# A change to a kernel

A Trainium2 kernel in raw Bass. Each change is traced through the code before it is run; then its result is given, and at the end why.

## The inputs

From the reference program:

~~~python
D_MODEL = 1024
BATCH = 1
SEQ = 256
DEPTH = 2
GRID_W = 64
CTX_LEN = 256
N_MIXERS = 4
N_MOD = 9
BLOCK_Q = 128
ROPE_BASE = 10000.0
EPS = 1e-6
NEG_INF = -1e30
D_FF = 2816
GQA_HEADS = 16
GQA_KV_HEADS = 4
GQA_HEAD_DIM = 64
GQA_WINDOW = 128
DIFF_HEADS = 8
DIFF_HEAD_DIM = 64
HGRN_HEADS = 8
HGRN_KEY_DIM = 128
HGRN_VAL_DIM = D_MODEL // HGRN_HEADS
HGRN_CHUNK = 64
MLA_HEADS = 16
MLA_Q_LORA = 256
MLA_KV_LORA = 256
MLA_NOPE = 64
MLA_ROPE = 32
MLA_V_DIM = 64
RET_HEADS = 4
RET_DK = 128
RET_DV = 128
RET_CHUNK = 128
RET_THETA = 10000.0
DIL_HEADS = 8
DIL_DH = 64
DIL_PATTERNS = ((128, 1), (512, 4), (2048, 16))
DIL_BLOCK = 128
ROPE_THETA = 500000.0
ROT_DIM = DIL_DH // 4
GLA_HEADS = 4
GLA_DK = (D_MODEL // 2) // GLA_HEADS
GLA_DV = D_MODEL // GLA_HEADS
GLA_LOWRANK = 16
GLA_TAU = 16.0
GLA_CHUNK = 64
FFN_HIDDEN = 2816
EVEN_IN = sum(EVEN_SIZES)
EVEN_MIX = RET_HEADS * RET_DV + DIL_HEADS * DIL_DH
GLA_IN = sum(GLA_SIZES)
GLA_MIX = GLA_HEADS * GLA_DV
def setup_inputs(seed=0):
    out = dict(first_inputs(seed))
    for name, value in second_inputs(seed + 1).items():
        if name != "x":
            out[name + "_2"] = value
    return out
def setup_inputs(seed=0):
    import zlib
    import numpy as np
    out = dict(_drawn_inputs(seed))
    spreads = {}
    factors = {'gqa_sinks': 8.0, 'diff_subln_w': 2.794, 'gla_b_a_2': 2.782}
    for name, (base, spread) in spreads.items():
        noise = np.random.default_rng([zlib.crc32(name.encode()), seed]).standard_normal(out[name].shape)
        drawn = base * np.exp(spread * noise) if base else spread * noise
        out[name] = jnp.asarray(drawn.astype(out[name].dtype))
    for name, factor in factors.items():
        out[name] = (out[name] * factor).astype(out[name].dtype)
    return out
~~~

## The kernel

This version passes the check below. Parts that the changes do not touch are left out, as marked.

~~~python
import math
from contextlib import ExitStack
import numpy as np
import concourse.bass as bass
from concourse import mybir
F32 = mybir.dt.float32
F32R = mybir.dt.float32r
U32 = mybir.dt.uint32
ACTF = mybir.ActivationFunctionType
ALU = mybir.AluOpType
AX = mybir.AxisListType
P = 128
S = 256
D = 1024
DT = D // P
# ... lines 16 to 22 left out
H_GQA, KV_GQA, HD = 16, 4, 64
# ... lines 24 to 27 left out
ADA_FIRST = 20
# ... lines 29 to 38 left out
def rope_angles(kind):
    pos = np.arange(S, dtype=np.float32)
    if kind == "axial":
        inv = (10000.0 ** (-np.arange(0, 32, 2, dtype=np.float32) / 32)).astype(np.float32)
        row, col = np.floor(pos / 64), pos % 64
# ... lines 44 to 85 left out
COLS = {"norm_w": 48, "final_norm_w": 8, "ada_b": 144, "pre2": 16, "mix2": 16, "post2": 16, "final2": 8,
        "subln": 1, "sinks": 16}
COL_AT = dict(zip(COLS, np.cumsum([0] + list(COLS.values()))[:-1].tolist()))
N_COLS = sum(COLS.values())
class Gemm:
    def __init__(self, kind, iters, k, t, src, rhs=None, ready=None, dst=None, gate=None, hid0=0, i0=0, ada=None, scale=None):
        self.scale = scale
# ... lines 93 to 98 stand in the diff
        self.order = [("w", b) for b in range(4)]
        self.down = kind == "res" and k == FT
        if self.down:
            self.order = [("w", b) for b in range(12)]
        self.n = len(self.order)
        self.p0 = self.e0 = self.r0 = self.a0 = 0
        self.norm = None
# ... lines 106 to 108 left out
def build(nc, A):
    ctx = ExitStack()
    with ctx:
        def sem(name):
            return ctx.enter_context(nc.semaphore(name))
        def sb(name, shape, dt=F32, stack=ctx):
            return stack.enter_context(nc.sbuf_tensor(name, shape, dt))
        xT = sb("xT", [P, DT, 2 * S])
        XH = sb("XH", [P, DT, 2 * S], F32R)
        XL = sb("XL", [P, DT, 2 * S], F32R)
        raw = sb("raw", [P, 4, DT, P])
        WH = sb("WH", [P, 4, DT, P], F32R)
        WL = sb("WL", [P, 4, DT, P], F32R)
        mods = sb("mods", [P, 2 * ADA_TILES, 2])
        scaleA = sb("scaleA", [P, 2, 3, DT, 2])
        gates = sb("gates", [P, 2, 3, DT, 2])
        halves = sb("halves", [P, 2, DT])
        cols = sb("cols", [P, N_COLS])
        csil = sb("csil", [P, DT, 2])
        c_all = sb("c_all", [P, 2, D])
        a_rows = sb("a_rows", [P, 2, D])
        a_prod = sb("a_prod", [P, D], mybir.dt.bfloat16)
        a_acc = sb("a_acc", [P, 4, 2])
        f_acc = sb("f_acc", [P, 12, 2])
        ones_d = sb("ones_d", [P, P])
        ones_e = sb("ones_e", [P, P])
        ones_1 = sb("ones_1", [P, P])
        ident = sb("ident", [P, P])
        sq = sb("sq", [P, 2, 2 * S])
        rstd = sb("rstd", [P, 2 * S])
        tn = sb("tn", [P, 2, 2 * S])
# ... lines 140 to 145 stand in the diff
            stack = ExitStack()
            got = [sb(n, s, d, stack) for n, s, d in specs]
            stack.close()
            return got
# ... lines 150 to 179 left out
        psum = ctx.enter_context(nc.psum_tensor("bank", [P, 8, 512], F32))
        bank = [psum[:, i, :] for i in range(8)]
# ... lines 182 to 197 left out
        piece_done = sem("piece_done")
        act_bank = sem("act_bank")
        dve_bank = sem("dve_bank")
        res_done = sem("res_done")
        hid_high = sem("hid_high")
        hid_low = sem("hid_low")
# ... lines 204 to 210 stand in the diff
        sg_ready = sem("sg_ready")
        dve_self = sem("dve_self")
        act_self = sem("act_self")
        tables = sem("tables")
# ... lines 215 to 218 left out
        gemms = []
        state = {"p0": 0, "e0": 0, "r0": 0, "norms": 0, "hid": 0, "split": 0, "mul": 0, "diag": 0, "spread": 0, "scaled": 0, "a0": ADA_FIRST // 4}
        steps = []
        def add(g):
            g.s0 = state["scaled"]
            if g.kind == "up" and g.scale:
                state["scaled"] += g.iters
            g.p0, g.e0, g.r0, g.a0 = state["p0"], state["e0"], state["r0"], state["a0"]
            state["p0"] += g.n * g.iters
            if g.kind == "res":
                state["r0"] += 4 * g.iters
            else:
                state["e0"] += g.iters
            if g.ada is not None:
                state["a0"] += g.iters
            gemms.append(g)
            steps.append(("gemm", g))
            return g
        def x_in(k, t):
            return XH[:, k, 0:t], XL[:, k, 0:t]
        def x_scaled(k, t):
# ... lines 240 to 258 stand in the diff
            return n
# ... lines 260 to 267 stand in the diff
        def ffn(n, t, gate, wg, wu, wd, ada=((KH, None),)):
            ready, hid0, i0 = (lambda k: (n_low, n["h0"] + k + 1)), state["hid"], 0
            for iters, tile in ada:
                def src(i, kind, b, i0=i0):
                    return at((wg, wu)[b % 2], i * 2 + (2 * i0 + b // 2))
                add(Gemm("up", iters, DT, t, src, x_scaled if n["defer"] else x_in, ready, hid0=hid0, i0=i0, ada=tile,
                         scale=n if n["defer"] else None))
# ... lines 275 to 277 left out
            add(Gemm("res", 2, FT, t, lambda i, _, b: at(f"{wd}{b % 3}", i * 4 + b // 3),
                     hid_in, lambda k: (hid_low, hid0 + k + 3), gate=gate, scale=n if n["defer"] else None))
            state["hid"] += FT
            steps.append(("ffn_end", None))
        def proj(n, w, iters, t, dst, col0=0, groups=None, side=None):
            src = (lambda i, _, b: at(w, i * 4 + (col0 // P + b))) if groups is None else (
                lambda i, _, b: at(w, groups[i] * 4 + col0 // P + b))
            g = add(Gemm("proj", iters, DT, t, src,
                            x_scaled if n["defer"] else x_in, lambda k: (n_low, n["h0"] + k + 1), dst=dst,
                            scale=n if n["defer"] else None))
# ... lines 288 to 339 left out
        last = (2 * ADA_TILES - A2) // 4
        in_ffn = [[(KH, ADA_FIRST)], [((ADA_TILES - A1) // 4, A1), (KH - (ADA_TILES - A1) // 4, ADA_TILES)],
                  [(last, A2), (KH - last, None)]]
        for l in range(2):
# ... lines 344 to 346 left out
                mixer(0, ada_norm(0, 1, 2 * S), [("gqa_w_in", 3, 2 * S, g_proj, 0, [2, 0, 1], GQA_SIDE)], "gqa_w_out", 2 * S, gate1(0, 1))
            else:
                mixer(1, ada_norm(1, 1, 2 * S), [("diff_w_in", 2, S, d_q, 0), ("diff_w_in", 4, 2 * S, d_kv, 1024, [2, 3, 0, 1], DIFF_SIDE)],
                      "diff_w_out", S, gate1(1, 1))
# ... lines 351 to 360 stand in the diff
            else:
                mixer(3, n, [("gla_w_in_2", 6, S, a_proj, 0, None, GLA_SIDE)], "gla_w_out_2", S, gate2(1))
            n = plain_norm("post2", l)
            ffn(n, S, gate2(0), f"ffn_post_w_gate_2{l}", f"ffn_post_w_up_2{l}", f"ffn_post_w_down_2{l}")
        plain_norm("final2", 0, "out")
# ... lines 366 to 369 left out
        following = {id(g): nxt for g, nxt in zip(gemms, gemms[1:] + [None])}
# ... lines 371 to 446 left out
        rs = {n: sem("ret_" + n) for n in ("sq", "og", "var", "root", "on", "high", "silu", "vc")}
# ... lines 448 to 473 left out
        def _(sp):
            sp.dma_start(c_all[:, :, :], A["c_all"]).then_inc(call_loaded, 16)
            for c in range(8):
# ... lines 477 to 479 left out
                if c == 3:
                    for j in range(3):
                        sp.dma_start(raw[:, j, :, :], gemms[0].src(0, "w", j)).then_inc(raw_ready[j], 16)
# ... lines 483 to 501 left out
        def _(pool):
            pool.dma_start(cols[:, :], A["cols"]).then_inc(in_loaded, 16)
            pool.dma_start(csil[:, :, :], A["c_cols"]).then_inc(in_loaded, 16)
            pool.dma_start(ident[:, :], A["ident"]).then_inc(in_loaded, 16)
            pool.dma_start(xT[:, :, :], A["xT"].rearrange("(k p) n -> p k n", p=P)).then_inc(x_loaded, 16)
# ... lines 507 to 526 left out
            def ada_load(g):
                if g is gemms[0]:
                    pool.wait_ge(f_rows, 2)
                for t in range(g.ada - ADA_FIRST, g.ada - ADA_FIRST + 4 * g.iters):
                    if t > 1:
# ... lines 532 to 538 stand in the diff
                        pool.wait_ge(sq_sum, DT * n["i"])
                    else:
                        pool.wait_ge(sq_sum, DT * n["i"] + k)
                    nc.gpsimd.tensor_tensor(sq[:, 0, 0:t], sq[:, 0, 0:t], sq[:, 1, 0:t], ALU.add).then_inc(sq_sum, 2 if k == 1 else 1)
            for kind, what in steps:
                if kind == "gemm" and what.norm:
                    gather_squares(what.norm)
# ... lines 546 to 554 left out
        def _(pe):
# ... lines 556 to 593 left out
            def fresh_pieces(g, group):
                for k in range(DT):
# ... lines 596 to 604 left out
                    if k == 3 and g.scale and gathered[0] is g.scale:
                        gathered_sum(g.scale)
                        gathered[0] = None
            gathered = [None]
            def square_sum(n, k):
                pe.wait_ge(sq_ready, DT * n["i"] + k + 1)
                nc.tensor.matmul(bank[6][:, 0:n["t"]], ones_d[:, :], sq[:, k % 2, 0:n["t"]],
                                 start=k == 0, stop=k == DT - 1).then_inc(sq_sum, 1)
            def gathered_sum(n):
                pe.wait_ge(sq_sum, DT * n["i"] + DT - 1)
                nc.tensor.matmul(bank[6][:, 0:n["t"]], ones_d[:, :], sq[:, 0, 0:n["t"]], start=True, stop=False)
                pe.wait_ge(sq_ready, DT * n["i"] + DT)
                nc.tensor.matmul(bank[6][:, 0:n["t"]], ones_d[:, :], sq[:, 1, 0:n["t"]],
                                 start=False, stop=True).then_inc(sq_sum, 1)
            def token_sums(n):
                pe.wait_ge(sq_sum, DT * n["i"] + DT - 1)
                for c in range(n["blocks"]):
                    nc.tensor.matmul(bank[6][:, c:c + 1], sq[:, 0, c * P:(c + 1) * P], ones_d[:, 0:1], start=c == 0, stop=False)
                pe.wait_ge(sq_ready, DT * n["i"] + DT)
# ... lines 624 to 630 stand in the diff
                    last = nc.tensor.matmul(bank[6][:, c * P:(c + 1) * P], ones_1[:, :], sq[:, 0, c * P:(c + 1) * P], start=True, stop=True)
                last.then_inc(n_spread, 1)
            def keep_running(count):
                for _ in range(count):
                    nc.tensor.matmul(bank[7][:, 0:P], ident[:, :], ident[:, :], start=True, stop=True)
            def gemm(g):
# ... lines 637 to 650 left out
                else:
                    with pe.Fori(1, g.iters) as i:
                        turn(i, False)
                if g.norm:
# ... lines 655 to 666 stand in the diff
                    rope_turn(m, n)
                elif what == "v":
                    blocks, _ = v_groups(m)[n]
                    if m == 2:
# ... lines 671 to 681 left out
                    for j, blk in enumerate(blocks):
# ... lines 683 to 701 left out
            def rope_turn(m, n):
# ... lines 703 to 707 left out
                    free_seven()
                    seven["rope"] += 1
                elif n >= 2:
                    pe.wait_ge(rot_read[m], n - 1)
# ... lines 712 to 718 stand in the diff
                        first_chunks(k // 2, k // 2 + 2)
                    square_sum(n, k)
                if n["i"] == 0:
                    first_chunks(4, 8)
# ... lines 723 to 897 left out
            def ret_var(h):
                pe.wait_ge(rs["sq"], h + 1)
# ... lines 900 to 903 left out
                nc.tensor.matmul(bank[6 + h % 2][:, 0:S], ones_e[:, :], sq[:, h % 2, 0:S], start=True, stop=True).then_inc(rs["var"], 1)
# ... lines 905 to 948 left out
            def gla_state_products(h):
# ... lines 950 to 958 left out
                for n in range(3):
                    b0 = (n % 2) * 64
                    nc.tensor.matmul(gla_kv(h, n), a_kn[b0:b0 + 64, n // 2, h * P:(h + 1) * P],
                                     a_vn[b0:b0 + 64, n // 2, h * 256:(h + 1) * 256], start=True, stop=True).then_inc(gs["kv"], 1)
            def gla_out(h):
                pe.wait_ge(gs["sm"], h + 1)
                pe.wait_ge(gs["st"], 3 * h + 3)
                if h >= 2:
                    pe.wait_ge(gs["sq"], h - 1)
# ... lines 968 to 979 left out
            def gla_var(h):
                pe.wait_ge(gs["sq"], h + 1)
# ... lines 982 to 1008 left out
        def _(act):
            count = [0]
            def link(ins):
                count[0] += 1
                ins.then_inc(act_self, 1)
                act.wait_ge(act_self, count[0])
# ... lines 1015 to 1019 left out
            def high(g, i, j):
# ... lines 1021 to 1024 left out
                nc.scalar.activation(WH[:, b, 0:g.depth(j), :], raw[:, b, 0:g.depth(j), :], ACTF.Copy).then_inc(h_done, 1)
            def body(g, i, after):
                q = i * g.n + g.p0
                t = g.t
                for j, (kind, b) in enumerate(g.order):
# ... lines 1030 to 1035 left out
                    if g.kind == "proj" and b % 2 == 0 and not g.scale:
                        act.wait_ge(piece_done, q + (j + 1))
                        nc.scalar.activation(g.dst[:, bass.ds(tile_of(g, i, b), 1), 0:t], bank[b][:, 0:t].rearrange("p (o n) -> p o n", o=1),
                                             ACTF.Copy).then_inc(act_bank, 1)
# ... lines 1040 to 1053 left out
            def side(g, what, n):
                m = g.mix
                if what == "v":
                    act.wait_ge(v_turned[m], n + 1)
                    nc.scalar.activation(v_groups(m)[n][1], v_bank(m, n).rearrange("p (g n) -> p g n", g=4),
                                         ACTF.Copy).then_inc(v_stored[m], 1)
                elif what == "swap":
                    act.wait_ge(kswap, n + 1)
                    nc.scalar.activation(g_ks[:, n, :], bank[6 + n], ACTF.Copy).then_inc(kswap_stored, 1)
                elif what == "softplus":
                    act.wait_ge(gs["znabs"], 2)
                    link(nc.scalar.activation(a_la[:, :, :], a_la[:, :, :], ACTF.Exp))
                    nc.scalar.activation(a_la[:, :, :], a_la[:, :, :], ACTF.Ln, bias=ones_1[:, 0:1]).then_inc(gs["ln"], 1)
# ... lines 1067 to 1069 left out
                elif what == "en":
                    act.wait_ge(gs["bd"], 1)
                    nc.scalar.activation(a_el[:, :, :], a_el[:, :, :], ACTF.Exp).then_inc(gs["el"], 1)
                    nc.scalar.activation(a_en[:, :, :], a_b[:, :, :], ACTF.Exp, scale=-1.0).then_inc(gs["eb"], 1)
                elif what == "kturn":
                    for t in range(2):
                        act.wait_ge(gs["kturn"], t + 1)
                        nc.scalar.activation(a_kn[:, t, :], bank[4 + t][:, :], ACTF.Copy).then_inc(gs["kstore"], 1)
# ... lines 1078 to 1091 left out
            def scaled_high(n, k):
                act.wait_ge(res_done, x_ready(n, k))
                nc.scalar.activation(XH[:, k, S:2 * S], xT[:, k, 0:S], ACTF.Copy, scale=n["weight"](k, 0)).then_inc(n_high, 1)
            def square(n, k):
# ... lines 1096 to 1102 stand in the diff
                nc.scalar.activation(HH[:, bass.ds(f, 1), 0:g.t], hf[:, half:half + 1, 0:g.t], ACTF.Copy).then_inc(hid_high, 1)
            def gemm(g):
                if g.kind == "up":
                    act.wait_ge(arena_free, turn[0])
# ... lines 1107 to 1116 left out
                        body(g, i, (g, i + 1))
                nxt = following[id(g)]
                if g.norm:
                    nc.scalar.activation(root_seed[:, :], eps[:, :], ACTF.Sqrt)
# ... lines 1121 to 1126 stand in the diff
                    if k == 0 and n["i"] > 0:
                        act.wait_ge(n_mul, n["mul0"])
                    if k >= 2 or n["i"] > 0:
# ... lines 1130 to 1136 stand in the diff
                if n["i"] == 0:
                    for b in range(3):
                        high(gemms[0], 0, b)
                    for h in range(2):
                        act.wait_ge(f_rows, h + 1)
                        nc.scalar.activation(sg[0:2, h, :], bank[7 - 2 * h][0:2, :], ACTF.Copy).then_inc(f_copied, 1)
                for k in range(DT):
                    act.wait_ge(n_mul, n["mul0"] + k + 1)
                    if n["shift"]:
                        for half in range(t // S):
                            cs = slice(half * S, half * S + S)
                            last = nc.scalar.activation(XH[:, k, cs], tn[:, k % 2, cs], ACTF.Identity, bias=n["shift"](k, half))
                    else:
                        last = nc.scalar.activation(XH[:, k, 0:t], tn[:, k % 2, 0:t], ACTF.Copy)
                    last.then_inc(n_high, 1)
                    if n["i"] == 0 and k == 3:
                        high(gemms[0], 0, 3)
            def dil_step(n):
                if 1 <= n <= len(L_JOBS):
# ... lines 1156 to 1159 left out
                    nc.scalar.activation(l_pt[:, s % 2, :], bank[5][:, 0:S], ACTF.Copy).then_inc(l_sem["pt"], 1)
                if n < len(L_JOBS):
                    act.wait_ge(l_sem["nm"], n + 1)
                    nc.scalar.activation(l_s[:, n % 4, :], l_s[:, n % 4, :], ACTF.Exp, bias=l_small[:, n, 0:1], scale=HD ** -0.5,
                                         accum_out=l_small[:, n, 2:3]).then_inc(l_sem["exp"], 1)
                o = dil_pair(n - 3)
                if o is not None:
                    act.wait_ge(l_sem["o_turned"], o + 1)
                    nc.scalar.activation(XH[:, 4 + o, 0:S], bank[7][:, 0:S], ACTF.Copy).then_inc(l_sem["o_high"], 1)
# ... lines 1169 to 1173 left out
            def mix0():
                n = len(G_JOBS)
                for s in range(n + 4):
                    if s >= 6 and s % 3 == 0:
                        pair_high((s - 6) // 3)
                    if 2 <= s < n + 2:
# ... lines 1180 to 1182 left out
                        nc.scalar.activation(g_pt[:, s % 2, :, :], psum[:, 4:6, :], ACTF.Copy).then_inc(g_sem["pt"], 1)
                    if s < n:
# ... lines 1185 to 1191 left out
                        for m in range(2):
                            for c in range(parts):
                                i = m * parts + c
                                last = nc.scalar.activation(p[:, m, c, :], logits[:, m, c, :], ACTF.Exp, bias=nm[:, i:i + 1],
                                                            scale=HD ** -0.5, accum_out=g_sum[:, s % 2, i:i + 1])
# ... lines 1197 to 1200 left out
            def pair_high(p):
                act.wait_ge(g_sem["o_done"], 3 * p + 3)
                nc.scalar.activation(XH[:, p, :], bank[6 + p % 2], ACTF.Copy).then_inc(g_sem["x_high"], 1)
            def mix1():
                n = len(D_JOBS)
                for s in range(n + 5):
                    if 2 <= s < n + 2:
# ... lines 1208 to 1210 left out
                        nc.scalar.activation(d_pt[:, s % 2, :], bank[4 + s % 2], ACTF.Copy).then_inc(d_sem["pt"], 1)
                    if s < n:
# ... lines 1213 to 1215 left out
                        for m in range(2):
                            last = nc.scalar.activation(d_p[:, s % 2, m, :], bank[2 * (s % 2) + m], ACTF.Exp, bias=d_small[:, s, m:m + 1],
                                                        scale=HD ** -0.5, accum_out=d_small[:, s, 2 + m:3 + m])
# ... lines 1219 to 1221 left out
                    if s >= 5:
# ... lines 1223 to 1227 left out
                        nc.scalar.activation(sq[:, (i // 4) % 2, (i % 4) * P:(i % 4 + 1) * P], d_o[:, t, h * P:(h + 1) * P],
                                             ACTF.Square, accum_out=d_ss[:, t * 8 + h:t * 8 + h + 1]).then_inc(d_sem["squared"], 1)
                act.wait_ge(d_sem["squared"], n)
                nc.scalar.activation(d_ss[:, :], d_ss[:, :], ACTF.Sqrt, scale=1.0 / P, bias=eps[:, 0:1]).then_inc(dif_root, 1)
                for i in range(4):
                    act.wait_ge(dif_turned, i + 1)
                    nc.scalar.activation(XH[:, 2 * i:2 * i + 2, 0:S], bank[i][:, :].rearrange("p (e n) -> p e n", e=2), ACTF.Copy,
                                         scale=d_lw[:, 0:1]).then_inc(dif_high, 1)
            def mix2():
# ... lines 1237 to 1239 left out
                for s in range(1, H_RET + 3):
                    if s <= H_RET:
# ... lines 1242 to 1245 left out
                        nc.scalar.activation(sq[:, h % 2, 0:S], bank[2 + h % 2][:, 0:S], ACTF.Square).then_inc(rs["sq"], 1)
                    if s == 1:
                        dil_step(18)
                    if 2 <= s <= H_RET + 1:
# ... lines 1250 to 1253 left out
                        nc.scalar.activation(tn[:, h % 2, 0:S], bank[6 + h % 2][:, 0:S], ACTF.Sqrt, bias=eps[:, 0:1]).then_inc(rs["root"], 1)
                    if s >= 3:
                        h = s - 3
                        act.wait_ge(rs["on"], h + 1)
                        nc.scalar.activation(XH[:, h, 0:S], r_o[:, h, :], ACTF.Copy).then_inc(rs["high"], 1)
            def mix3():
                gla_silu(3)
                nc.scalar.activation(root_seed[:, :], eps[:, :], ACTF.Sqrt)
                for s in range(1, H_GLA + 3):
                    if s <= H_GLA:
# ... lines 1264 to 1267 left out
                        nc.scalar.activation(sq[:, h % 2, :], bank[4 + h % 2], ACTF.Square).then_inc(gs["sq"], 1)
                    if 2 <= s <= H_GLA + 1:
# ... lines 1270 to 1273 left out
                        nc.scalar.activation(tn[:, h % 2, 0:S], bank[6 + h % 2][:, 0:S], ACTF.Sqrt, bias=eps[:, 0:1]).then_inc(gs["root"], 1)
                    if s >= 3:
                        h = s - 3
                        act.wait_ge(gs["on"], h + 1)
                        nc.scalar.activation(XH[:, 2 * h:2 * h + 2, 0:S], a_o[:, 2 * h:2 * h + 2, :], ACTF.Copy).then_inc(gs["high"], 1)
# ... lines 1279 to 1290 left out
            act.wait_ge(n_mul, state["mul"])
            act.dma_start(A["out"].rearrange("(k p) n -> p k n", p=P), xT[:, :, 0:S]).then_inc(out_done, 16)
            act.wait_ge(out_done, 16)
        @block.vector
        def _(dve):
            count = [0]
            def link(ins):
                count[0] += 1
                ins.then_inc(dve_self, 1)
                dve.wait_ge(dve_self, count[0])
# ... lines 1301 to 1306 left out
            nc.vector.memset(eps[:, :], EPS).then_inc(hid_low, 2)
# ... lines 1308 to 1329 left out
            def first_keep(c0, n):
                dve.wait_ge(f_dot, 2 * (c0 + n))
                bias = cols[:, ab + 8 + c0:ab + 8 + c0 + n].rearrange("p (n o) -> p n o", o=1).to_broadcast([P, n, 2])
                nc.vector.tensor_tensor(mods[:, 8 + c0:8 + c0 + n, :], f_acc[:, c0:c0 + n, :], bias, ALU.add).then_inc(ada_out, n // 4)
            def first():
# ... lines 1335 to 1337 left out
                dve.wait_ge(n_root, 1)
# ... lines 1339 to 1350 left out
                bias = cols[:, ab:ab + 8].rearrange("p (n o) -> p n o", o=1).to_broadcast([P, 8, 2])
# ... lines 1352 to 1358 left out
            def ada_dot(g, i, b):
                dve.wait_ge(ada_in[b % 2], i * 32 + ((g.ada - ADA_FIRST) // 2 + b // 2 + 1) * 16)
                if b == 0:
                    dve.wait_ge(ada_out, i + g.a0)
# ... lines 1363 to 1366 left out
            def ada_keep(g, i):
                tile = i * 4 + g.ada
                dve.wait_ge(ada_sum, i * 8 + (2 * (g.ada - ADA_FIRST) + 10))
                bias = cols[:, bass.ds(tile + ab, 4)].rearrange("p (n o) -> p n o", o=1).to_broadcast([P, 4, 2])
                nc.vector.tensor_tensor(mods[:, bass.ds(tile, 4), :], a_acc[:, :, :], bias, ALU.add).then_inc(ada_out, 1)
            def derive(t0, t1):
                dve.wait_ge(ada_out, t1 // 4)
                for l in range(2):
                    for n in range(3):
# ... lines 1376 to 1381 left out
                        if t0 < m0 + 3 * DT <= t1:
                            link(nc.vector.tensor_scalar(gates[:, l, n], mods[:, m0 + 2 * DT:m0 + 3 * DT, :],
# ... lines 1384 to 1386 left out
            def body(g, i, after):
                q, t = i * g.n + g.p0, g.t
                for j, (kind, b) in enumerate(g.order):
                    if g.kind == "up":
                        half = b // 2
                        if b % 2 == 0 and g.scale:
                            dve.wait_ge(piece_done, q + (j + 1))
                            nc.vector.tensor_tensor(sg[:, half, S:S + t], bank[b][:, 0:t], rstd[:, 0:t], ALU.mult).then_inc(act_bank, 1)
                        if b % 2:
                            dve.wait_ge(piece_done, q + (j + 1))
                            if g.scale:
# ... lines 1398 to 1402 left out
                    if g.kind == "proj" and g.scale:
                        dve.wait_ge(piece_done, q + (j + 1))
                        nc.vector.tensor_tensor(g.dst[:, bass.ds(tile_of(g, i, b), 1), 0:t].rearrange("p o n -> p (o n)"), bank[b][:, 0:t],
                                                rstd[:, 0:t], ALU.mult).then_inc(dve_bank if b % 2 else act_bank, 1)
                    elif g.kind == "proj" and b % 2:
                        dve.wait_ge(piece_done, q + (j + 1))
                        nc.vector.tensor_copy(g.dst[:, bass.ds(tile_of(g, i, b), 1), 0:t],
                                              bank[b][:, 0:t].rearrange("p (o n) -> p o n", o=1)).then_inc(dve_bank, 1)
                    if g.kind == "res" and (b % 3 == 2 or not g.down):
# ... lines 1412 to 1417 stand in the diff
                        for half in range(t // S):
                            cs = slice(half * S, half * S + S)
                            x = xT[:, bass.ds(d, 1), cs]
                            last = nc.vector.scalar_tensor_tensor(
                                out=x, in0=src[:, cs].rearrange("p (o n) -> p o n", o=1), scalar=g.gate(d, half), in1=x,
                                op0=ALU.mult, op1=ALU.add)
                        last.then_inc(res_done, 1)
                        if g.norm and g.norm["defer"]:
                            scaled_low(g.norm, res_tile(g, i, b))
# ... lines 1427 to 1434 left out
                    for what, n in g.side.get((i, j), []) if g.side else []:
# ... lines 1436 to 1443 left out
                        elif what == "lam_in":
                            lam_in()
                        elif what == "lam_out":
                            lam_out()
                if g.ada is not None:
                    ada_keep(g, i)
            def scaled_low(n, k):
                dve.wait_ge(n_high, n["h0"] + k + 1)
                nc.vector.scalar_tensor_tensor(out=XL[:, k, S:2 * S], in0=xT[:, k, 0:S], scalar=n["weight"](k, 0),
                                               in1=XH[:, k, S:2 * S].bitcast(F32), op0=ALU.mult, op1=ALU.subtract).then_inc(n_low, 1)
            def hidden_low(g, i, half):
                f = i * 2 + (2 * g.i0 + half)
                dve.wait_ge(hid_high, g.hid0 + f + 1)
                nc.vector.tensor_tensor(HL[:, bass.ds(f, 1), 0:g.t], hf[:, half:half + 1, 0:g.t],
                                        HH[:, bass.ds(f, 1), 0:g.t].bitcast(F32), ALU.subtract).then_inc(hid_low, 1)
            def gemm(g):
                if g is gemms[0]:
# ... lines 1461 to 1468 left out
                    with dve.Fori(0, g.iters - 1) as i:
                        body(g, i, (g, i + 1))
                nxt = following[id(g)]
# ... lines 1472 to 1492 stand in the diff
                    for half in range(t // S):
# ... lines 1494 to 1500 stand in the diff
                    if n["shift"]:
                        for half in range(t // S):
                            cs = slice(half * S, half * S + S)
                            last = nc.vector.scalar_tensor_tensor(
                                out=XL[:, k, cs], in0=tn[:, k % 2, cs], scalar=n["shift"](k, half),
                                in1=XH[:, k, cs].bitcast(F32), op0=ALU.add, op1=ALU.subtract)
                    else:
                        last = nc.vector.tensor_tensor(XL[:, k, 0:t], tn[:, k % 2, 0:t], XH[:, k, 0:t].bitcast(F32), ALU.subtract)
                    last.then_inc(n_low, 1)
                if n["mode"] != "split":
# ... lines 1511 to 1514 left out
                for k in range(DT):
# ... lines 1516 to 1518 left out
                    if n["i"] == 0 and k == 3:
                        low(gemms[0], 0, 3)
            def dil_step(n):
                if n < len(L_JOBS):
# ... lines 1523 to 1526 left out
                    link(nc.vector.tensor_tensor_reduce(out=l_s[:, n % 4, :], in0=bank[4][:, 0:S], in1=r_dmask[:, L_JOBS[n][1], :], scale=1.0,
                                                        scalar=-3e38, op0=ALU.add, op1=ALU.max, accum_out=sm[:, 6:7]))
                    nc.vector.tensor_scalar(sm[:, 0:1], sm[:, 6:7], -HD ** -0.5, None, ALU.mult).then_inc(l_sem["nm"], 1)
                if 1 <= n <= len(L_JOBS):
                    sm = l_small[:, n - 1, :]
                    dve.wait_ge(l_sem["exp"], n)
                    nc.vector.reciprocal(sm[:, 6:7], sm[:, 2:3]).then_inc(l_sem["rec"], 1)
# ... lines 1534 to 1597 left out
            def gqa_pair_low(p):
                dve.wait_ge(g_sem["x_high"], p + 1)
                nc.vector.tensor_tensor(XL[:, p, :], bank[6 + p % 2], XH[:, p, :].bitcast(F32), ALU.subtract).then_inc(mix_out[0], 1)
# ... lines 1601 to 1643 left out
            def mix1():
# ... lines 1645 to 1660 left out
                for i in range(4):
                    dve.wait_ge(dif_high, i + 1)
                    nc.vector.scalar_tensor_tensor(
                        out=XL[:, 2 * i:2 * i + 2, 0:S], in0=bank[i][:, :].rearrange("p (e n) -> p e n", e=2), scalar=d_lw[:, 0:1],
                        in1=XH[:, 2 * i:2 * i + 2, 0:S].bitcast(F32), op0=ALU.mult, op1=ALU.subtract).then_inc(mix_out[1], 2)
# ... lines 1666 to 1670 left out
            def mix2():
# ... lines 1672 to 1674 left out
                for s in range(1, H_RET + 3):
                    if s <= H_RET:
                        h = s - 1
                        dve.wait_ge(rs["sq"], h + 1)
# ... lines 1679 to 1690 left out
                    if s >= 3:
                        h = s - 3
                        dve.wait_ge(rs["high"], h + 1)
                        nc.vector.tensor_tensor(XL[:, h, 0:S], r_o[:, h, :], XH[:, h, 0:S].bitcast(F32), ALU.subtract).then_inc(mix_out[2], 1)
# ... lines 1695 to 1698 left out
            def gla_lowc(_):
                dve.wait_ge(gs["low"], 1)
                nc.vector.tensor_tensor(a_low[:, :], bank[4][0:GLA_R, 0:S], rstd[0:GLA_R, 0:S], ALU.mult).then_inc(gs["lowc"], 1)
# ... lines 1702 to 1741 left out
            def mix3():
                for s in range(H_GLA + 3):
# ... lines 1744 to 1759 left out
                    if 1 <= s <= H_GLA:
                        h = s - 1
                        dve.wait_ge(gs["sq"], h + 1)
# ... lines 1763 to 1772 left out
                    if s >= 3:
                        h = s - 3
                        dve.wait_ge(gs["high"], h + 1)
                        nc.vector.tensor_tensor(XL[:, 2 * h:2 * h + 2, 0:S], a_o[:, 2 * h:2 * h + 2, :],
                                                XH[:, 2 * h:2 * h + 2, 0:S].bitcast(F32), ALU.subtract).then_inc(mix_out[3], 2)
# ... lines 1778 to 1799 left out
def kernel(**inputs):
    import concourse.bacc as bacc
    from concourse.bass_utils import run_bass_kernel_spmd as run
    def col(a):
# ... lines 1804 to 1821 left out
    both = np.stack([np.asarray(inputs["c"]).reshape(-1), np.asarray(inputs["c_ctx"]).reshape(-1)])
# ... lines 1823 to 1840 left out
~~~

## The check

Each version is built for the chip and then run in the instruction-level simulator with its race detector on. The run must end, and the outputs must be finite and agree with the reference within bounds. A version can fail by a data race, a semaphore race, a deadlock, NaN or inf, wrong values, a read of memory that it has not written, or a refusal by the build. The simulator fills memory that was never written with NaN and refuses most reads of bytes that still belong to an earlier tile.

## Change 1, to the kernel above

~~~diff
--- before.py
+++ after.py
@@ -93,6 +93,7 @@
         self.side = {}
         self.tiles_at = None
         self.mix = None
+        self.renorm = None
         self.kind, self.iters, self.k, self.t, self.src, self.rhs, self.ready = kind, iters, k, t, src, rhs, ready
         self.dst, self.gate, self.hid0, self.i0 = dst, gate, hid0, i0
         self.ada = ada
@@ -140,6 +141,7 @@
         sg = sb("sg", [P, 2, 2 * S])
         hf = tn
         eps = sb("eps", [P, 1])
+        joint_w = sb("joint_w", [P, DT])
         token = sb("token", [P, 16])
         root_seed = sb("root_seed", [P, 1])
         def arena(*specs):
@@ -204,7 +206,7 @@
         sq_ready = sem("sq_ready")
         sq_sum = sem("sq_sum")
         n_root = sem("n_root")
-        n_diag, n_spread = sem("n_diag"), sem("n_spread")
+        n_diag, n_spread, n_both = sem("n_diag"), sem("n_spread"), sem("n_both")
         n_mul = sem("n_mul")
         n_high = sem("n_high")
         n_low = sem("n_low")
@@ -240,19 +242,21 @@
             return XH[:, k, S:S + t], XL[:, k, S:S + t]
         def hid_in(k, t):
             return HH[:, k, 0:t], HL[:, k, 0:t]
-        def norm(t, weight, shift=None, mode="split"):
+        def norm(t, weight, shift=None, mode="split", joined=None):
             n = dict(i=state["norms"], t=t, weight=weight, shift=shift, mode=mode, h0=state["split"],
                      last=gemms[-1] if gemms and gemms[-1].kind == "res" and steps[-1][0] != "norm" else None)
             n["defer"] = mode == "split" and shift is None and n["last"] is not None
             n["col"] = mode == "split" and shift is not None and n["last"] is not None
-            n["blocks"] = t // P if n["col"] else 0
+            n["joined"], n["ahead"] = joined, mode == "replace"
+            n["col"] = n["col"] or n["ahead"]
+            n["blocks"] = 2 * t // P if n["ahead"] else t // P if n["col"] else 0
             n["dg0"], n["sp0"] = state["diag"], state["spread"]
             state["diag"] += n["blocks"]
             state["spread"] += 1 if n["col"] else 0
             n["mul0"] = state["mul"]
             state["norms"] += 1
             state["split"] += DT if mode == "split" else 0
-            state["mul"] += 0 if n["defer"] else DT
+            state["mul"] += 0 if n["defer"] or n["ahead"] else DT
             if n["last"]:
                 n["last"].norm = n
             steps.append(("norm", n))
@@ -260,8 +264,10 @@
         def ada_norm(l, n, t):
             return norm(t, lambda k, half: scaleA[:, l, n, k, half:half + 1],
                         lambda k, half: mods[:, l * ADA_TILES + 3 * n * DT + k, half:half + 1])
-        def plain_norm(name, l, mode="split"):
+        def plain_norm(name, l, mode="split", joined=None):
             at = COL_AT[name] + DT * l
+            if joined:
+                return norm(S, lambda k, half: joint_w[:, k:k + 1], None, mode, joined)
             return norm(S, lambda k, half: cols[:, at + k:at + k + 1], None, mode)
         def at(name, d):
             return A[name][bass.ds(d, 1), :, :, :].rearrange("o p k n -> (o p) k n")
@@ -351,10 +357,12 @@
             t = 2 * S if l == 0 else S
             ffn(ada_norm(l, 2, t), t, gate1(l, 2), f"ffn_w_gate{2 * l + 1}", f"ffn_w_up{2 * l + 1}", f"ffn_w_down{2 * l + 1}",
                 in_ffn[1] if l == 0 else ((KH, None),))
-        plain_norm("final_norm_w", 0, "replace")
+        ahead = plain_norm("final_norm_w", 0, "replace")
         for l in range(2):
-            n = plain_norm("pre2", l)
+            n = plain_norm("pre2", l, joined=ahead if l == 0 else None)
             ffn(n, S, gate2(0), f"ffn_pre_w_gate_2{l}", f"ffn_pre_w_up_2{l}", f"ffn_pre_w_down_2{l}")
+            if l == 0:
+                gemms[-1].renorm = ahead
             n = plain_norm("mix2", l)
             if l == 0:
                 mixer(2, n, [("ab_w_in_2", 7, S, r_proj, 0, [4, 5, 6, 0, 1, 2, 3], RET_SIDE)], "ab_w_out_2", S, gate2(1))
@@ -532,7 +540,7 @@
                         pool.wait_ge(ada_sum, 2 * t)
                     pool.dma_start(a_rows[:, t % 2, :].rearrange("p (k n) -> p k n", k=DT), at("ada_t", t)).then_inc(ada_in[t % 2], 16)
             def gather_squares(n):
-                t = n["t"]
+                t = 2 * n["t"] if n["ahead"] else n["t"]
                 for k in range(1, DT - 1):
                     pool.wait_ge(sq_ready, DT * n["i"] + k + 1)
                     if k == 1:
@@ -624,7 +632,7 @@
                 for c in range(n["blocks"]):
                     last = nc.tensor.matmul(bank[6][:, c:c + 1], sq[:, 1, c * P:(c + 1) * P], ones_d[:, 0:1],
                                             start=False, stop=c == n["blocks"] - 1)
-                last.then_inc(sq_sum, 1)
+                last.then_inc(sq_sum, DT + 1 if n["ahead"] else 1)
             def spread(n):
                 for c in range(n["blocks"]):
                     pe.wait_ge(n_diag, n["dg0"] + c + 1)
@@ -655,12 +663,11 @@
                     gathered[0] = g.norm
                     if g.norm["col"]:
                         token_sums(g.norm)
-                        keep_running(4)
+                        keep_running(10 if g.norm["ahead"] else 4)
                         spread(g.norm)
                         keep_running(10 if g.t == 2 * S else 6)
                     elif not g.norm["defer"]:
                         gathered_sum(g.norm)
-                        keep_running(16)
             def side(g, what, n):
                 m = g.mix
                 if what == "rope":
@@ -712,7 +719,7 @@
                 nc.tensor.matmul(rope_bank(m, n).rearrange("p (e n) -> p e n", e=2), rot[:, :], src[:, tile:tile + 2, 0:S], start=True,
                                  stop=True).then_inc(rot_done[m], 1)
             def norm_sums(n):
-                if n["last"]:
+                if n["last"] or n["joined"]:
                     return
                 for k in range(DT):
                     if n["i"] == 0 and k % 4 == 0:
@@ -1096,7 +1103,10 @@
                 t = n["t"]
                 act.wait_ge(res_done, x_ready(n, k))
                 act.wait_ge(sq_sum, DT * n["i"] + (k if k > 1 else 0))
-                nc.scalar.activation(sq[:, min(k, 1), 0:t], xT[:, k, 0:t], ACTF.Square).then_inc(sq_ready, 1)
+                if n["ahead"]:
+                    nc.scalar.activation(sq[:, min(k, 1), t:2 * t], xT[:, k, 0:t], ACTF.Square, scale=n["weight"](k, 0))
+                nc.scalar.activation(sq[:, min(k, 1), 0:t], xT[:, k, 0:t], ACTF.Square).then_inc(
+                    sq_ready, DT + 1 if n["ahead"] and k == DT - 1 else 1)
             def hidden(g, i, half):
                 f = i * 2 + (2 * g.i0 + half)
                 act.wait_ge(dve_bank, 2 * (g.e0 + i) + (3 + half))
@@ -1121,6 +1131,13 @@
                 body(g, g.iters - 1, (nxt, 0) if nxt else None)
             def norm_act(n):
                 t = n["t"]
+                if n["joined"]:
+                    act.wait_ge(n_both, 1)
+                    nc.scalar.activation(rstd[:, 2:4], rstd[:, 2:4], ACTF.Sqrt, bias=eps[:, 0:1]).then_inc(n_root, 1)
+                    for k in range(DT):
+                        act.wait_ge(n_mul, n["mul0"] + k + 1)
+                        nc.scalar.activation(XH[:, k, 0:t], tn[:, k % 2, 0:t], ACTF.Copy).then_inc(n_high, 1)
+                    return
                 for k in range(DT if not n["last"] else 0):
                     if k == 0 and n["i"] == 0:
                         act.wait_ge(x_loaded, 16)
@@ -1130,7 +1147,7 @@
                         act.wait_ge(sq_sum, DT * n["i"] + k - 1)
                     nc.scalar.activation(sq[:, k % 2, 0:t], xT[:, k, 0:t], ACTF.Square).then_inc(sq_ready, 1)
                 act.wait_ge(sq_sum, DT * n["i"] + DT)
-                w = n["blocks"] if n["col"] else t
+                w = t // P if n["col"] else t
                 nc.scalar.activation(rstd[:, 0:w], bank[6][:, 0:w], ACTF.Sqrt, bias=eps[:, 0:1]).then_inc(n_root, 1)
                 if n["mode"] != "split" or n["defer"]:
                     return
@@ -1412,6 +1429,11 @@
                         dve.wait_ge(piece_done, q + (j + 1))
                         d = res_tile(g, i, b)
                         src = bank[4 + d_bank(g, b)]
+                        if g.renorm:
+                            x = xT[:, bass.ds(d, 1), 0:S]
+                            link(nc.vector.scalar_tensor_tensor(
+                                out=x, in0=x, scalar=g.renorm["weight"](d, 0), in1=bank[6][:, 0:S].rearrange("p (o n) -> p o n", o=1),
+                                op0=ALU.mult, op1=ALU.mult))
                         if g.scale:
                             src = tn[:, d_bank(g, b), S:2 * S]
                             link(nc.vector.tensor_tensor(src, bank[4 + d_bank(g, b)][:, 0:t], rstd[:, 0:t], ALU.mult))
@@ -1472,21 +1494,34 @@
                 body(g, g.iters - 1, (nxt, 0) if nxt else None)
             def norm_dve(n):
                 t, i0 = n["t"], DT * n["i"]
+                col = n["joined"] or n
+                if n["ahead"]:
+                    a0, b0 = COL_AT["final_norm_w"], COL_AT["pre2"]
+                    link(nc.vector.tensor_tensor(joint_w[:, :], cols[:, a0:a0 + DT], cols[:, b0:b0 + DT], ALU.mult))
+                    dve.wait_ge(n_root, n["i"] + 1)
+                    link(nc.vector.reciprocal(rstd[:, 0:2], rstd[:, 0:2]))
+                    link(nc.vector.tensor_tensor(rstd[:, 2:4], bank[6][:, 2:4], rstd[:, 0:2], ALU.mult))
+                    nc.vector.tensor_tensor(rstd[:, 2:4], rstd[:, 2:4], rstd[:, 0:2], ALU.mult).then_inc(n_both, 1)
+                    return
                 if n["i"] == 0:
                     dve.wait_ge(x_loaded, 16)
                 if n["i"] > 0:
                     dve.wait_ge(n_root, n["i"] + 1)
-                    w = n["blocks"] if n["col"] else t
-                    link(nc.vector.reciprocal(rstd[:, 0:w], rstd[:, 0:w]))
+                    if n["joined"]:
+                        link(nc.vector.reciprocal(rstd[:, 2:4], rstd[:, 2:4]))
+                        link(nc.vector.tensor_tensor(rstd[:, 2:4], rstd[:, 2:4], rstd[:, 0:2], ALU.mult))
+                    else:
+                        w = n["blocks"] if n["col"] else t
+                        link(nc.vector.reciprocal(rstd[:, 0:w], rstd[:, 0:w]))
                 if n["defer"]:
                     return
                 r = rstd
-                if n["col"]:
-                    for c in range(n["blocks"]):
+                if col["col"]:
+                    for c in range(col["blocks"]):
                         nc.vector.tensor_scalar(sq[:, 0, c * P:(c + 1) * P], ident[:, :], rstd[:, c:c + 1], None,
                                                 ALU.mult).then_inc(n_diag, 1)
                     r = bank[6]
-                    dve.wait_ge(n_spread, n["sp0"] + 1)
+                    dve.wait_ge(n_spread, col["sp0"] + 1)
                 def scaled(k):
                     if n["mode"] == "split" and k >= 2:
                         dve.wait_ge(n_low, n["h0"] + k - 1)
@@ -1494,7 +1529,7 @@
                         cs = slice(half * S, half * S + S)
                         dst = tn[:, k % 2, cs] if n["mode"] == "split" else xT[:, k, cs]
                         last = nc.vector.scalar_tensor_tensor(out=dst, in0=xT[:, k, cs], scalar=n["weight"](k, half),
-                                                              in1=r[:, cs], op0=ALU.mult, op1=ALU.mult)
+                                                              in1=r[:, S:2 * S] if n["joined"] else r[:, cs], op0=ALU.mult, op1=ALU.mult)
                     last.then_inc(n_mul, 1)
                 def rest(k):
                     dve.wait_ge(n_high, n["h0"] + k + 1)
~~~

### Trace

1. Hunks in order.
- Gemm gains `renorm`. `joint_w` [P, 8] F32 is new (32 bytes a partition). Semaphore `n_both` is new.
- `norm` gains `joined` and `ahead`. The "replace" norm becomes `col` with `blocks` = 4 and adds nothing to `mul`.
- `plain_norm` passes `joint_w` as weight when joined. The first pre2 norm is joined to `ahead`, and its down gemm gets `renorm`.
- Pool: `gather_squares` is 512 wide for ahead.
- PE: `token_sums` adds DT + 1 to `sq_sum`; `keep_running` counts change; `norm_sums` returns for joined.
- ACT: `square` writes a second half of `sq`, and `sq_ready` gets 9 at k = 7. `norm_act` has a joined branch, and w = t // P.
- DVE: `renorm` in the res body reads bank 6; `norm_dve` has ahead and joined branches; the spread is read at S:2S.

2. Which flags result? Ahead follows `("ffn_end", None)`, so `last` is the preceding down gemm: defer False, col True, blocks 2·256/128 = 4. Joined follows a norm step, so `last` is None: defer False, col False, blocks 0, mul += 8. Its ffn therefore gets `scale` None and `x_in`. The following mix2 norm has `last` = the renorm gemm and is deferred.

3. Do the square counts still line up? Let ahead be index i. ACT adds 1 for k = 0..6 and 9 at k = 7: 16. Pool adds 2 at k = 1 and 1 for k = 2..6: 7; PE adds 9: total 16. Joined adds nothing to either. Mix2 has index i + 2 and waits `DT * n["i"]`, exactly 16 above ahead's base. `token_sums` waits for `DT*i + DT`: sq_ready stands at base + 7 until the jump to base + 16, so the wait passes only after the last square.

4. Is the unsignalled Square at t:2t covered? It precedes, on ACT, the Square that carries `sq_ready`. The Trainium skill's PSUM page calls the ScalarE queue strict FIFO and says engine-attached updates fire on completion; the file already signals several activations with `last.then_inc`. Before overwriting sq[:, 1] at k = 2, ACT waits sq_sum ≥ base + 2, which Pool's 512-wide add at k = 1 gives. At k = 7 it waits base + 7, after Pool's k = 6 add. All 512 columns are written before Pool and PE read them.

5. Arithmetic. Bank 6 columns 0:2 hold mean x², and 2:4 hold mean (w·x)². ACT takes the root of 0:2 with eps. DVE inverts (r1), then forms columns 2:4 times r1 twice, which is the second norm's mean square. ACT adds eps and takes the root, DVE inverts and multiplies by r1. The spread puts r1 in 0:256 and r1·r2 in 256:512. `scaled` computes x·joint_w·r1·r2 from `r[:, S:2 * S]`. Later `renorm` makes x·w·r1 before the residual is added. The mathematics agrees with two successive norms.

6. Could the new handshake deadlock? DVE ahead waits n_root i + 1 (ACT's first root), then increments `n_both`. ACT joined waits n_both 1 and raises n_root to i + 2. DVE joined waits `n["i"] + 1` = i + 2, writes four diagonals, and waits `col["sp0"] + 1`. PE has reached `spread` after `token_sums` and needs n_diag dg0 + 1..4. No cycle forms.

7. RAW on DVE: `joint_w`, the first reciprocal and the first product are linked. The second product signals `n_both`, and DVE rereads that data only after n_root. Both joined operations are linked before the diagonals. `joint_w` is written before any `scaled`. Each vector operation has at most one PSUM tensor input, as the Trainium skill's PSUM page requires. ACT and DVE reads of bank 6 are separated by n_root, and spread's writes follow n_diag.

8. Removed writes: xT is no longer replaced, so n_mul loses eight increments; `mul0` and the final wait use the reduced state. ACT's joined branch waits `mul0 + k + 1`. Each tn slot is reused only after n_low for k − 2. `keep_running` carries no waits, so removing 16 drops no order. `gathered[0]` holds ahead briefly, but the joined up gemm has `scale` None.

9. Does bank 6 survive until `renorm`? The printed up work uses banks 0 to 3; down uses `bank[4 + d_bank]`, and `tn[:, d_bank(g, b), S:2*S]` limits d_bank to 0 or 1. So r1 stays. The `renorm` operand shapes are [128, 1, 256], and the same `weight(k, 0)` form already serves `scaled_low` for this gemm.

10. What may overwrite bank 6 first? Mix2's `gathered_sum`, called after k = 3 of the first projection. Its first matmul waits only sq_sum ≥ base + 7: tiles 0..6 stored, squared and gathered. Tile 7's renorm read of bank 6 is not implied by that wait. Ready counts for k = 0..3 need only scaled_low of tile 3.

11. Does another wait close it? The first pieces of the projection need low weights that DVE splits inside the down body. A low split placed after j = 11 would follow tile 7's update, and a PE wait on it would order the read. Lines 596 to 604, 637 to 650 and 1427 to 1434 are left out, so the group and lookahead are unknown. In time, DVE's read starts right after tile 7's last piece, while PE must first run four k steps of its pieces. No printed line proves a race here, and none excludes it.

12. Forecast: counts, values and operands close. The riskiest access is tile 7's bank 6 read against `gathered_sum`, with closure expected in the weight-split waits. The nearest printed line, the wait for `DT * n["i"] + DT - 1`, closes tiles 0..6 only. A pass is more likely than not; a data race is the main alternative.

Verdict before the run: it passes the check (chance of passing: 62 in 100).

### Result

The version failed with a data race.

~~~text
PsumBankConflict: PSUM bank conflict (core 0): PE WRITE(bank) and the earlier DVE READ(bank) both use PSUM bank 6, partitions 0-31, and nothing orders them: the earlier instruction is DVE instruction #1897 and engine PE is only synchronized with DVE instructions through #1896.
Prior Instruction I-19455 : DVE TensorScalarPtr wait:S[piece_done]>=392 out=[dt.float32@xT_set+3584:[[4096, 128], [1, 256]]] in=[dt.float32@xT_set+3584:[[4096, 128], [1, 256]], dt.float32@cols_set+55:[[273, 128], [1, 1]], dt.float32@bank_set+3072:[[4096, 128], [1, 256]]] op0=AluOpType.mult reverse0=False op1=AluOpType.mult reverse1=False apply_transpose=False is_tensor_scalar_addr=False is_scalar_tensor_tensor=True is_tensor_tensor_scan=False negate_second_output=False  update:S[dve_self]++1
Current Instruction I-9024 :  PE Matmult wait:S[sq_sum]>=71 out=[dt.float32@bank_set+3072:[[4096, 128], [1, 256]]] in=[dt.float32@sq_set:[[1024, 128], [1, 256]], dt.float32@ones_d_set:[[128, 128], [1, 128]]] start_tensor_calc=True stop_tensor_calc=False tile_size=(128, 128) tile_position=(0, 0) 
~~~

## Trying a fix

Step 10 found this: DVE #1897 is the `renorm` read at xT_set+3584, tile 7, and PE's `sq_sum` >= 71 is 8 * 8 + 7 in `gathered_sum`. The first matmul needs the tile 7 square's `sq_ready`, already awaited before the second.

~~~diff
--- before.py
+++ after.py
@@ -620,4 +620,6 @@
                                  start=k == 0, stop=k == DT - 1).then_inc(sq_sum, 1)
             def gathered_sum(n):
+                if n["last"].renorm:
+                    pe.wait_ge(sq_ready, DT * n["i"] + DT)
                 pe.wait_ge(sq_sum, DT * n["i"] + DT - 1)
                 nc.tensor.matmul(bank[6][:, 0:n["t"]], ones_d[:, :], sq[:, 0, 0:n["t"]], start=True, stop=False)
~~~

The square of tile 7 waits `res_done`, which DVE raises after the linked `renorm` read, so the earlier `sq_ready` wait at 72 orders that read before the bank 6 write. PE already needed this count one matmul later, with no PE work between that ACT could need, so no deadlock is added. No count changes. The main risk is a later fault that the stop at this matmul hid, such as wrong values or another bank conflict. Chance of passing: 86 in 100.

The patched version passed the check.

The patched version passed, as a simulator run only; it was not run on a chip. The added `sq_ready` wait cures the fault: `square` waits for `res_done`, and DVE raises that after the linked read. The patch keeps the whole change. It gives up the overlap of the first matmul over the gathered tiles with tile 7's update and square. The count that `square` waits for comes from `x_ready`, which stands in the lines left out; that it covers tile 7's update rests on the passing run.

## Why change 1 failed

The deciding rule is the Trainium skill's PSUM page: TensorE writes and VectorE accesses to one bank and quadrant must be kept apart by semaphore. Before the change ACT alone read the sums, into `rstd`, and the down loop never read bank 6. The result on a chip could be harmed (not run): overlap raises `PSUM_COLLISION` and can corrupt the read, and an earlier matmul would replace the factor r1.

The trace in hindsight. Step 10 had the exact pair: "Tile 7's renorm read of bank 6 is not implied by that wait." Step 12 then let it go with "closure expected in the weight-split waits", an order no quoted line gave, after step 11 had remarked that PE "must first run four k steps", which is timing and orders nothing.

The printed lines were enough to forecast a data race as the likelier result, though the lines left out could have held another wait. Only the second matmul of `gathered_sum` waited for the last tile's `sq_ready`. The failing run shows that no other wait covered the first, and the patched version passes with that same count awaited one matmul sooner.

Step 9's "So r1 stays" held only until that first matmul. The counts of steps 3 and 10 recount correctly: ahead leaves 64, and mix2 waits 71.

To carry over. When a change makes a PSUM bank's contents live into a later per-tile loop, match the last tile's read against the first later instruction of another engine that writes to the bank. A wait satisfied by the tile before it does not order that read, and likely timing is no substitute.
